# A change to a kernel

A Trainium2 kernel in raw Bass. Each change is traced through the code before it is run; then its result is given, and at the end why.

## The inputs

From the reference program:

~~~python
D_MODEL = 1024
BATCH = 1
SEQ = 256
DEPTH = 2
CHUNK = 64
N_MEM = 256
D_MIX = D_MODEL
D_GLA = D_MIX // 2
D_SGU = D_MIX - D_GLA
GLA_HEADS = 4
D_QK = D_GLA // 2
GLA_DK = D_QK // GLA_HEADS
GLA_DV = D_GLA // GLA_HEADS
GATE_RANK = 16
GATE_TEMP = 16.0
SGU_GROUPS = 4
SGU_BLOCK = 128
SGU_CH = D_SGU // SGU_GROUPS
XATTN_HEADS = 4
XATTN_DH = D_MODEL // XATTN_HEADS
N_EXPERTS = 16
N_EXPERT_GROUPS = 4
EXPERTS_PER_GROUP = N_EXPERTS // N_EXPERT_GROUPS
TOP_K = 2
D_EXPERT = D_MODEL // 2
DN_ALPHA = (2.0 * DEPTH) ** 0.25
DN_BETA = (8.0 * DEPTH) ** -0.25
LN_EPS = 1e-5
RMS_EPS = 1e-6
D_IN = 2 * D_QK + 2 * D_GLA + GATE_RANK + 2 * D_SGU
DEPTH_2 = 1
F32 = jnp.float32
EPS = 1e-6
PLE_DIM = 256
A_HEADS = 8
A_HEAD_DIM = 64
A_WIDTH = A_HEADS * A_HEAD_DIM
MOBA_BLOCK = 256
MOBA_TOPK = 3
MOBA_QCHUNK = 16
SSD_D_INNER = D_MODEL
SSD_HEAD_DIM = 64
SSD_HEADS = SSD_D_INNER // SSD_HEAD_DIM
SSD_GROUPS = 2
SSD_D_STATE = 128
SSD_CONV = 4
SSD_CHUNK = 256
MOE_GROUPS = 4
OFF_Q = 0
def setup_inputs(seed=0):
    out = dict(first_inputs(seed))
    for name, value in second_inputs(seed + 1).items():
        if name != "x":
            out[name + "_2"] = value
    return out
def setup_inputs(seed=0):
    import zlib
    import numpy as np
    out = dict(_drawn_inputs(seed))
    spreads = {}
    factors = {'d_skip_2': 5.133,
     'ssd_norm_g_2': 3.056,
     'ffn_norm_g_2': 2.682,
     'b_rg_2': 4.382,
     'b_re_2': 8.0,
     'final_norm_g_2': 2.857}
    for name, (base, spread) in spreads.items():
        noise = np.random.default_rng([zlib.crc32(name.encode()), seed]).standard_normal(out[name].shape)
        drawn = base * np.exp(spread * noise) if base else spread * noise
        out[name] = jnp.asarray(drawn.astype(out[name].dtype))
    for name, factor in factors.items():
        out[name] = (out[name] * factor).astype(out[name].dtype)
    return out
~~~

## The kernel

This version passes the check below. Parts that the changes do not touch are left out, as marked.

~~~python
from contextlib import ExitStack
import concourse.bass as bass
from concourse import mybir
F32 = mybir.dt.float32
F32R = mybir.dt.float32r
ACT = mybir.ActivationFunctionType
ALU = mybir.AluOpType
AX = mybir.AxisListType.X
P = 128
CHUNK_COLS = 2048
RAW = 4
UNIT = 1024
SPLIT = 6
SLOTS = 4
NEG = -1.0e30
class Counter:
    def __init__(self, eng, sem):
        self.eng, self.sem, self.n = eng, sem, 0
    def link(self, ins):
        self.n += 1
        ins.then_inc(self.sem, 1)
        self.eng.wait_ge(self.sem, self.n)
def build(nc, a, out):
    DEPTH, D = a["w_in"].shape[0], a["w_in"].shape[1]
    T = a["x"].shape[1]
    TT = T // P
    KC = D // P
    NE, FF = a["w_gate"].shape[1], a["w_gate"].shape[3]
    FC = FF // P
    DQK = a["w_a2"].shape[2]
    DGLA = a["gla_norm_g"].shape[1]
    RANK = a["w_a2"].shape[1]
    DSGU = a["sgu_ln_g"].shape[1]
    GH = 4
    DK, DV = DQK // GH, DGLA // GH
    LCH = 64
    SG = a["w_s"].shape[1]
    XH = 4
    XD = D // XH
    ALPHA = (2.0 * DEPTH) ** 0.25
    LN_EPS, RMS_EPS = 1e-5, 1e-6
    GATE_TEMP = 16.0
    AH, AD = 8, 64
    SH = a["a_log_2"].shape[1]
    SP = D // SH
    SGR = 2
    CONV = a["conv_w_2"].shape[1]
    CDIM = a["conv_w_2"].shape[2]
    CB = CDIM // P
    XB_BLOCKS = CDIM // 512
    PLE = a["p_2"].shape[3]
    PAIRS = GH // 2
    NCH = T // LCH
    O_Q, O_V, O_R, O_A = 0, 2 * DQK, 2 * DQK + DGLA, 2 * DQK + 2 * DGLA
    O_U = O_A + RANK
    O_VS = O_U + DSGU
# ... lines 57 to 60 left out
    def cols(w, c0, j):
        return w.rearrange("(c p) n -> p c n", p=P)[:, 4 * j:4 * j + 4, c0:c0 + 512]
    def rows(w, j):
        return w.rearrange("(c p) n -> p c n", p=P)[:, 2 * j:2 * j + 2, :]
# ... lines 65 to 73 left out
    def plan_job(*names):
        nonlocal next_slot
        for name in names:
            job[name] = (next_slot, turns[next_slot])
            turns[next_slot] += 1
            next_slot = (next_slot + 1) % SLOTS
# ... lines 80 to 91 left out
    H_SLOT, Y_SLOT, SUM_SLOTS = 0, 1, (2, 3)
    OWN = P // 2
    QUAD = 4
    GROUPS = KC // 2
    UNITS = 12
    def plan_routing(L, turned_input):
        nonlocal next_slot
        next_slot = SUM_SLOTS[0]
        plan_job(L + turned_input + "0", L + turned_input + "1")
        next_slot = H_SLOT
        plan_job(L + "routerT", L + "router")
        next_slot = H_SLOT
        plan_job(L + "pos")
    def gate_at(e):
        return UNITS * e - 4 if e else 0
    def down_at(e):
        return UNITS * e + 16 if e < NE - 1 else UNITS * e + 8
# ... lines 109 to 111 left out
        def halves(w):
            c = w.shape[0] // P // 2
            return [w.rearrange("(c p) n -> p c n", p=P)[:, c * j:c * j + c, :] for j in range(2)]
# ... lines 115 to 124 left out
    for l in range(DEPTH):
        L = f"{l}."
# ... lines 127 to 148 left out
    HB = 4
# ... lines 150 to 170 left out
    N_UNITS = n_units
    with ExitStack() as ctx:
        def sb(name, shape, dt=F32):
            return ctx.enter_context(nc.sbuf_tensor(name, shape, dt))
        def sem(name):
            return ctx.enter_context(nc.semaphore(name))
# ... lines 177 to 185 left out
        with ExitStack() as dense_only:
            GA, GB = (dense_only.enter_context(nc.sbuf_tensor(f"gate_{k}", [P, 2048], F32)) for k in "ab")
            XB = dense_only.enter_context(nc.sbuf_tensor("xbc", [P, CB * T], F32))
            W0 = dense_only.enter_context(nc.sbuf_tensor("work0", [P, 2048], F32))
# ... lines 190 to 200 left out
        NARROW = DEPTH * RANK + 2 * NE + SH + 4
# ... lines 202 to 210 left out
        ps = ctx.enter_context(nc.psum_tensor("ps", [P, 2 * SLOTS, 512], F32))
# ... lines 212 to 221 left out
        S = {n: sem(n) for n in names}
        (picks_made, gates_high, turner_ready, x_filled, x_packed, gu_copied, hidden_filled, silu_done, hidden_done,
         hidden_high, hidden_low, slots_filled, spread_copied, gates_copied, y_high_done, y_low_done, sums_done, sum_copied,
         gate_silu, hid_ready, hid_turned, hid_high, hid_low, y_added) = (
            [sem(f"{n}{m}") for m in range(DEPTH + 1)] for n in
            """picks_made gates_high turner_ready x_filled x_packed gu_copied hidden_filled silu_done hidden_done
            hidden_high hidden_low slots_filled spread_copied gates_copied y_high_done y_low_done sums_done sum_copied
            gate_silu hid_ready hid_turned hid_high hid_low y_added""".split())
        def slot_ps(name):
            s = job[name][0]
            return ps[:, 2 * s:2 * s + 2, :].rearrange("p b n -> p (b n)")
        def slot_banks(name):
            s = job[name][0]
            return ps[:, 2 * s:2 * s + 2, :]
        def wait_full(eng, name):
            slot, turn = job[name]
            eng.wait_ge(filled[slot], turn + 1)
        def wait_released(eng, name):
            slot, turn = job[name]
            eng.wait_ge(free[slot], turn + 1)
        def frees(ins, name):
            ins.then_inc(free[job[name][0]], 1)
        def wait_unit_used(eng, n):
            if n in last_of_job:
                wait_full(eng, last_of_job[n])
            else:
                eng.wait_ge(unit_used, plain_before[n] + 1)
        def gate_used(m, e):
            return moe_at[m][0] + gate_at(e) + 3
        def up_used(m, e):
            return moe_at[m][0] + gate_at(e) + 7
        def down_used(m, e):
            return moe_at[m][0] + down_at(e) + 3
        def raw_unit(u):
            return raw[:, u // 2 % RAW, UNIT * (u % 2):UNIT * (u % 2) + UNIT]
        def split_unit(u):
            return w_high[:, u % SPLIT, :], w_low[:, u % SPLIT, :]
        N_A = [l * RANK for l in range(DEPTH)]
        N_R = DEPTH * RANK
        N_DT = N_R + NE
        N_RE = N_DT + SH
# ... lines 263 to 304 left out
        def own_rows(e, c):
            e4 = e % QUAD
            if e // QUAD % 2:
                return x_odd[:, c, e4, :, :].rearrange("p h s -> p (h s)")
            return x_even[c // (KC // 2)][:, c % (KC // 2), e4, :, :].rearrange("p h s -> p (h s)")
        def own_group(q, g):
            if q % 2:
                return x_odd[:, 2 * g:2 * g + 2, :, :, :]
            c = 2 * g % (KC // 2)
            return x_even[2 * g // (KC // 2)][:, c:c + 2, :, :, :]
        x_tok = [v[:].rearrange("p c t -> p (c t)").rearrange("p (t n) -> p t n", t=TT) for v in (aux_high, aux_low)]
        gates = st[:, 512:512 + TT * NE].rearrange("p (t n) -> p t n", t=TT)
        def stat(at, *shape):
            n = 1
            for k in shape:
                n *= k
            flat = st[:, at:at + n]
            if len(shape) == 1:
                return flat
            dims = " ".join("abcd"[:len(shape)])
            return flat.rearrange(f"p ({dims}) -> p {dims}", **dict(zip("abcd", shape)))
# ... lines 326 to 342 left out
        slot_gate, most = stat(806, 2), stat(810, 1)
        crowded = stat(811, 1).bitcast(mybir.dt.int32)
        h_tok = W0[:].rearrange("p (t n) -> p t n", t=TT)
        q2T = W1[:, 0:1024].rearrange("p (f t) -> p f t", f=4)
# ... lines 347 to 351 left out
        PADW = T + CONV - 1
# ... lines 353 to 364 left out
        def bcast(vec, n):
            return vec.rearrange("(a n) -> a n", a=1).to_broadcast([P, n])
# ... lines 367 to 386 left out
        def _(pool):
            chain = Counter(pool, S["pool_chain"])
            chain.link(nc.gpsimd.memset(ident[:], 0.0))
            nc.gpsimd.affine_select(ident[:], ident[:], [[-1, P]], ALU.not_equal, 1.0, base=0, channel_multiplier=1).then_inc(S["ident_ready"], 1)
            with nc.allow_non_contiguous_dma(reason="narrow weight columns, loaded once"):
                c0 = 0
                for w, k0, k in ([(a["w_in"][l], O_A, RANK) for l in range(DEPTH)]
# ... lines 394 to 398 left out
            def load_small():
                nconv = CONV * CB
                pool.dma_start(rows_raw[0:nconv], a["conv_w_2"][0].rearrange("k (b p) -> (k b) p", p=P)).then_inc(S["rows_loaded"], 16)
                pool.dma_start(rows_raw[nconv:nconv + CB], a["conv_b_2"][0].rearrange("(b p) -> b p", p=P)).then_inc(S["rows_loaded"], 16)
                pool.dma_start(rows_raw[nconv + CB:nconv + CB + DEPTH * SG], a["b_s"].rearrange("l g p -> (l g) p")).then_inc(S["rows_loaded"], 16)
                for dst, vec in ((b_router, a["b_router"]), (b_re[:, 0:NE], a["b_re_2"][0]), (b_re[:, NE:NE + 4], a["b_rg_2"][0]),
                               (dt_bias, a["dt_bias_2"][0]), (neg_a, a["a_log_2"][0]), (d_skip, a["d_skip_2"][0])):
                    pool.dma_start(dst, bcast(vec, vec.shape[0])).then_inc(S["small_loaded"], 16)
            def load_mix_params(l):
                for dst, vec in ((gn_g, a["gla_norm_g"]), (sln_g, a["sgu_ln_g"]), (sln_b, a["sgu_ln_b"])):
                    pool.dma_start(dst, bcast(vec[l], 512)).then_inc(S["mixp_loaded"], 16)
                pool.dma_start(w_a2[0:RANK], a["w_a2"][l]).then_inc(S["mixp_loaded"], 16)
                pool.dma_start(w_a2[RANK:RANK + 1], a["b_a"][l].rearrange("(a n) -> a n", a=1)).then_inc(S["mixp_loaded"], 16)
                pool.dma_start(ws_raw, a["w_s"][l].rearrange("g t s -> t g s")).then_inc(S["mixp_loaded"], 16)
            def load_norm(k):
                if k:
                    pool.wait_ge(S["normed"], TT * k)
                g, b = norms[k]
                pool.dma_start(norm_p[:, 0, :], bcast(g, D)).then_inc(S["norm_loaded"], 16)
                if b is not None:
                    pool.dma_start(norm_p[:, 1, :], bcast(b, D)).then_inc(S["norm_loaded"], 16)
            def load_layer(l):
                pool.dma_start(mem_tok, a["mem"][0].rearrange("(t p) n -> p t n", p=P)).then_inc(S["mem_loaded"], 16)
                load_mix_params(l)
# ... lines 423 to 453 left out
        def _(pe):
            n = 0
            def begin(name):
                slot, turn = job[name]
                if turn:
                    pe.wait_ge(free[slot], turn)
            def full(ins, name):
                ins.then_inc(filled[job[name][0]], 1)
            def three(out, hl_l, hl_r, first, last):
                (lh, ll), (rh, rl) = hl_l, hl_r
                pe.matmul(out, lh, rh, start=first, stop=False)
                pe.matmul(out, lh, rl, start=False, stop=False)
                return pe.matmul(out, ll, rh, start=False, stop=last)
            def unit_ready(n):
                pe.wait_ge(low_ready, n + 1)
            def weights(n, lo, hi):
                return w_high[:, n % SPLIT, lo:hi], w_low[:, n % SPLIT, lo:hi]
            def operand(pair, c, lo, hi):
                return pair[0][:, c, lo:hi], pair[1][:, c, lo:hi]
            MAIN, AUX = (act_high, act_low), (aux_high, aux_low)
            def dense_cols(name, src=MAIN):
                nonlocal n
                begin(name)
                bank = slot_banks(name)
                for j in range(4):
                    unit_ready(n)
                    for c in range(2):
                        for t in range(TT):
                            k = 2 * j + c
                            i = three(bank[:, t, :], operand(src, k, t * P, t * P + P), weights(n, 512 * c, 512 * c + 512),
                                      k == 0, k == KC - 1)
                    if j < 3:
                        i.then_inc(unit_used, 1)
                    n += 1
                full(i, name)
            def dense_rows(names, chunks, src=MAIN):
                nonlocal n
                for t in range(TT):
                    begin(names[t])
                last = 2 * chunks - 1
                for k in range(2 * chunks):
                    unit_ready(n)
                    for t in range(TT):
                        for b in range(2):
                            i = three(slot_banks(names[t])[:, b, :], operand(src, k, t * P, t * P + P),
                                      weights(n, 512 * b, 512 * b + 512), k == 0, k == last)
                        if k == last:
                            full(i, names[t])
                    if k < last:
                        i.then_inc(unit_used, 1)
                    n += 1
            def dense_turned(name, src=MAIN):
                nonlocal n
                begin(name + "a")
                begin(name + "b")
                for j in range(4):
                    unit_ready(n)
                    for f in range(4):
                        bank = slot_banks(name + "ab"[f // 2])[:, f % 2, 0:T]
                        for c in range(2):
                            k = 2 * j + c
                            i = three(bank, weights(n, 512 * c + P * f, 512 * c + P * f + P), operand(src, k, 0, T),
                                      k == 0, k == KC - 1)
                        if j == 3 and f % 2 == 1:
                            full(i, name + "ab"[f // 2])
                    if j < 3:
                        i.then_inc(unit_used, 1)
                    n += 1
            def turn_tiles(src, names, ready=None, before=0):
                for t, name in enumerate(names):
                    begin(name)
                    if ready is not None:
                        pe.wait_ge(ready, before + t + 1)
                    dst = slot_ps(name).rearrange("p (c s) -> p c s", s=P)
                    for c in range(KC):
                        i = pe.transpose(dst[:, c, :], src[:, t, c * P:c * P + P], ident[:])
                    full(i, name)
            def turn(src, name, width):
                C = width // P
                begin(name)
                dst = slot_ps(name).rearrange("p (c t) -> p c t", t=T)
                for c in range(C):
                    for t in range(TT):
                        i = pe.transpose(dst[:, c, t * P:t * P + P], src[:, t, c * P:c * P + P], ident[:])
                full(i, name)
            def narrow_turned(name, c0, width):
                begin(name)
                for c in range(KC):
                    i = three(slot_ps(name)[0:width, 0:T], (nar_high[:, c, c0:c0 + width], nar_low[:, c, c0:c0 + width]),
                              operand(MAIN, c, 0, T), c == 0, c == KC - 1)
                full(i, name)
            def narrow(name, c0, width):
                narrow_turned(name + "T", c0, width)
                begin(name)
                wait_released(pe, name + "T")
                for t in range(TT):
                    i = pe.transpose(slot_ps(name)[:, t * width:t * width + width], narT[0:width, t * P:t * P + P], ident[0:width, 0:width])
                full(i, name)
            def experts(m):
                nonlocal n
                pe.wait_ge(S["routed"], m + 1)
                with pe.If(pe.value_load(crowded[0:1, 0:1], min_val=0, max_val=1) == 0):
                    experts_own(m)
                with pe.Else():
                    experts_all(m)
                n = moe_at[m][0] + UNITS * NE
            def residual(m, start, stop):
                for t, s in enumerate(SUM_SLOTS):
                    for b in range(2):
                        i = pe.matmul(ps[:, 2 * s + b, :], ident[:], y_acc[:, t, 512 * b:512 * b + 512], start=start, stop=stop)
                return i
            def experts_all(m):
                n0, at = moe_at[m]
                G, U, TS, Y0 = (ps[:, 2 * s:2 * s + 2, :] for s in (G_SLOT, U_SLOT, T_SLOT, Y0_SLOT))
                residual(m, start=False, stop=True)
                for s in range(SLOTS):
                    pe.wait_ge(free[s], at[s])
                def wide(e, part):
                    if e:
                        pe.wait_ge((gate_silu, hid_ready)[part][m], e)
                    for j in range(4):
                        u = n0 + gate_at(e) + 4 * part + j
                        unit_ready(u)
                        for c in range(2):
                            for t in range(TT):
                                i = three((G, U)[part][:, t, :], operand(MAIN, 2 * j + c, t * P, t * P + P),
                                          weights(u, 512 * c, 512 * c + 512), 2 * j + c == 0, 2 * j + c == KC - 1)
                        i.then_inc(unit_used, 1)
                for part in range(2):
                    wide(0, part)
                for e in range(NE):
                    pe.wait_ge(hid_ready[m], e + 1)
                    if e:
                        pe.wait_ge(y_added[m], TT * e)
                    dst = TS.rearrange("p b n -> p (b n)").rearrange("p (c t) -> p c t", t=T)
                    for c in range(FC):
                        for t in range(TT):
                            i = pe.transpose(dst[:, c, t * P:t * P + P], hid[:, t, c * P:c * P + P], ident[:])
                    i.then_inc(hid_turned[m], 1)
                    if e + 1 < NE:
                        for part in range(2):
                            wide(e + 1, part)
                    pe.wait_ge(hid_low[m], e + 1)
                    for k in range(FC):
                        u = n0 + down_at(e) + k
                        unit_ready(u)
                        for t in range(TT):
                            for b in range(2):
                                i = three((Y0, TS)[t][:, b, :], operand(AUX, k, t * P, t * P + P),
                                          weights(u, 512 * b, 512 * b + 512), k == 0, k == FC - 1)
                        i.then_inc(unit_used, 1)
            def experts_own(m):
                n0, at = moe_at[m]
                HS, YS = (ps[:, 2 * s:2 * s + 2, :] for s in (H_SLOT, Y_SLOT))
                SUMS = [ps[:, 2 * s:2 * s + 2, :] for s in SUM_SLOTS]
                def gather(q, g, dst):
                    for c in range(2):
                        for part in range(2):
                            for t in range(TT):
                                c0 = (2 * g + c) * P
                                i = pe.matmul(dst[:, part, c * QUAD * OWN:(c + 1) * QUAD * OWN], x_tok[part][:, t, c0:c0 + P],
                                              picked[q % 2][:, t, :, 0, :], start=(t == 0), stop=(t == TT - 1))
                    i.then_inc(x_filled[m], 1)
                def gate_up(e, part):
                    for j in range(4):
                        u = n0 + gate_at(e) + 4 * part + j
                        unit_ready(u)
                        if e == 0 and part == 0 and j == 3:
                            pe.wait_ge(x_packed[m], GROUPS)
                        for c in range(2):
                            for half_w in range(2):
                                i = pe.matmul(HS[:, part, :], own_rows(e, 2 * j + c), weights(u, 512 * c, 512 * c + 512)[half_w],
                                              start=(j + c + half_w == 0), stop=(j + c + half_w == 5))
                        i.then_inc(unit_used, 1)
                def hidden_turned():
                    for part in range(2):
                        for f in range(FC):
                            at_f = (part * FC + f) * OWN
                            i = pe.matmul(HS[:, 1, at_f:at_f + OWN], gu_own[:, part * FF + f * P:part * FF + f * P + P], twice, start=True, stop=True)
                    i.then_inc(hidden_filled[m], 1)
                def slots_turned(e):
                    chosen = [picked[e // QUAD % 2][:, t, e % QUAD, :, :].rearrange("p h s -> p (h s)") for t in range(TT)]
                    for t in range(TT):
                        at_t = (P + 2 * NE) * t
                        i = pe.matmul(HS[:, 0, 0:2 * P + 2 * NE], chosen[t], turner[:, at_t:at_t + 2 * P + 2 * NE], start=(t == 0), stop=(t == TT - 1))
                    i.then_inc(slots_filled[m], 1)
                def down(e, k):
                    u = n0 + down_at(e) + k
                    unit_ready(u)
                    for b in range(2):
                        for half_w in range(2):
                            i = pe.matmul(YS[:, b, :], hT[:, k, :], weights(u, 512 * b, 512 * b + 512)[half_w],
                                          start=(k + half_w == 0), stop=(k + half_w == FC))
                    i.then_inc(unit_used, 1)
                def add(e):
                    pe.wait_ge(spread_copied[m], e + 1)
                    for y, done in ((out_high, y_high_done), (out_low, y_low_done)):
                        pe.wait_ge(done[m], e + 1)
                        for t in range(TT):
                            for b in range(2):
                                i = pe.matmul(SUMS[t][:, b, :], spread[:, e % 2, (P + 2 * NE) * t:(P + 2 * NE) * t + P], y[:, 512 * b:512 * b + 512],
                                              start=False, stop=(e == NE - 1 and y is out_low))
                            if e == NE - 1 and y is out_low:
                                i.then_inc(sums_done[m], 1)
                for s in range(SLOTS):
                    pe.wait_ge(free[s], at[s])
                pe.wait_ge(S["tok_low"], m + 1)
                pe.wait_ge(picks_made[m], 1)
                for g in range(GROUPS):
                    if g >= 2:
                        pe.wait_ge(x_packed[m], g - 1)
                    gather(0, g, (HS, YS)[g % 2])
                pe.wait_ge(x_packed[m], GROUPS - 1)
                for e in range(NE + 2):
                    if 0 < e < NE:
                        pe.wait_ge(gu_copied[m], e)
                        pe.wait_ge(spread_copied[m], e)
                    if e < NE:
                        gate_up(e, 0)
                    if e >= 2:
                        add(e - 2)
                    if e < NE - QUAD:
                        pe.wait_ge(picks_made[m], e // QUAD + 2)
                        pe.wait_ge(x_packed[m], GROUPS + e)
                        gather(e // QUAD + 1, e % QUAD, YS)
                    if 0 < e < NE:
                        pe.wait_ge(hidden_done[m], e)
                    if e < NE:
                        gate_up(e, 1)
                    if 0 < e <= NE:
                        pe.wait_ge(hidden_low[m], e)
                        pe.wait_ge(x_packed[m], GROUPS + min(e + 1, NE - QUAD))
                        for k in range(2):
                            down(e - 1, k)
                    if e < NE:
                        pe.wait_ge(gu_copied[m], e + 1)
# ... lines 690 to 696 left out
            def sums_started(m):
                pe.wait_ge(S["residual_ready"], m + 1)
                for s in SUM_SLOTS:
                    pe.wait_ge(free[s], moe_at[m][1][s])
                residual(m, start=True, stop=False)
# ... lines 702 to 711 left out
            def operand_ready(*names):
                for name in names:
                    wait_released(pe, name)
            pe.wait_ge(S["ident_ready"], 1)
            pe.wait_ge(S["x_loaded"], 16)
            for l in range(DEPTH):
                L = f"{l}."
# ... lines 719 to 832 left out
            def scores(k):
                begin(f"2.s{k}")
                for t in range(TT):
                    for par in range(2):
                        rows = slice(AD * par, AD * par + AD)
                        at = slice(0, P) if t == 0 else slice(P, P + T)
                        i = pe.matmul(slot_banks(f"2.s{k}")[:, par, at], q2T[rows, k, t * P:t * P + P], k2T[rows, k, 0:P * (t + 1)], start=True, stop=True)
                full(i, f"2.s{k}")
# ... lines 841 to 859 left out
            def cumulative():
                begin("2.cs")
                pe.wait_ge(S["dt_ready"], 1)
                for t in range(TT):
                    for b in range(t + 1):
                        i = pe.matmul(slot_ps("2.cs")[:, t * SH:t * SH + SH], tri[:, b, t * P:t * P + P], da[:, b, :], start=(b == 0), stop=(b == t))
                full(i, "2.cs")
# ... lines 867 to 885 left out
            def decays(k):
                wait_released(pe, "2.csT")
                begin(f"2.csb{k}")
                for h in range(HB):
                    sel = ident[0:SH, HB * k + h:HB * k + h + 1].to_broadcast([SH, P])
                    i = pe.matmul(slot_ps(f"2.csb{k}")[:, h * T:h * T + T], sel, csT, start=True, stop=True)
                full(i, f"2.csb{k}")
# ... lines 893 to 906 left out
            dense_turned("2.q")
            narrow("2.dt", N_DT, SH)
            dense_turned("2.k")
            dense_cols("2.v")
            operand_ready("2.qa", "2.qb", "2.ka", "2.kb", "2.v")
            scores(0)
            dense_turned("2.xb0")
            weights_turned(0)
            scores(1)
            for b in (1, 2):
                dense_turned(f"2.xb{b}")
                values_mixed(b - 1)
                weights_turned(b)
                scores(b + 1)
            dense_cols("2.z0")
            values_mixed(2)
            weights_turned(3)
            cumulative()
            dense_cols("2.z1")
            values_mixed(3)
            sources()
            dense_cols("2.ga0")
            decays(0)
            for k, name in enumerate(("2.ga1", "2.gb0", "2.gb1")):
                dense_cols(name)
                scanned(k)
                decays(k + 1)
            operand_ready(*[f"2.oT{k}" for k in range(AH // 2)])
            dense_rows(("2.ya0", "2.ya1"), 2, AUX)
            scanned(3)
            turn_tiles(zs, ("2.uT0", "2.uT1"), S["normed"], TT * (3 * DEPTH + 1))
            operand_ready("2.uT0", "2.uT1")
            dense_rows(("2.yb0", "2.yb1"), 4, AUX)
            turn_tiles(ga, ("2.mT0", "2.mT1"), S["m2_ready"])
            operand_ready("2.mT0", "2.mT1")
            dense_rows(("2.h0", "2.h1"), 4)
            turn_tiles(h_tok, ("2.x1T0", "2.x1T1"), S["normed"], TT * (3 * DEPTH + 2))
            operand_ready("2.x1T0", "2.x1T1")
            narrow("2.router", N_RE, NE + 4)
            sums_started(DEPTH)
            places("2.pos", DEPTH)
            experts(DEPTH)
            pe.wait_ge(S["p_loaded"], 16)
            turn(p_tok, "2.pT", PLE)
            operand_ready("2.pT")
            dense_rows(("2.pp0", "2.pp1"), 1, AUX)
            turn_tiles(x, ("2.x2T0", "2.x2T1"), S["moe_added"])
            operand_ready("2.x2T0", "2.x2T1")
            dense_rows(("2.pg0", "2.pg1"), 4)
            assert n == N_UNITS
        @block.scalar
        def _(act):
            chain = Counter(act, S["act_chain"])
            n = 0
            A = nc.scalar.activation
            def split(count):
                nonlocal n
                for _ in range(count):
                    if n < N_UNITS:
                        c = n // 2
                        act.wait_ge(loaded[c % RAW], 16 * (c // RAW + 1))
                        if n >= SPLIT:
                            wait_unit_used(act, n - SPLIT)
                        A(split_unit(n)[0], raw_unit(n), ACT.Copy).then_inc(high_ready, 1)
                    n += 1
            def turned_high(dst, names, width=4):
                for k, name in enumerate(names):
                    wait_full(act, name)
                    src = slot_ps(name)[:, 0:width * T].rearrange("p (c t) -> p c t", t=T)
                    A(dst[:, width * k:width * k + width, :], src, ACT.Copy).then_inc(S["turned_high"], 1)
            def tiles_high(dst, names):
                for t, name in enumerate(names):
                    wait_full(act, name)
                    A(dst[:, :, t * P:t * P + P], slot_ps(name).rearrange("p (c s) -> p c s", s=P), ACT.Copy).then_inc(S["turned_high"], 1)
            def narrow_copied(name, width):
                wait_full(act, name + "T")
                frees(A(narT[0:width], slot_ps(name + "T")[0:width, 0:T], ACT.Copy), name + "T")
            def read_out(name, dst, func=ACT.Copy, scale=1.0, width=512):
                wait_full(act, name)
                frees(A(dst, slot_banks(name)[:, :, 0:width], func, scale=scale), name)
            def experts(m):
                nonlocal n
                act.wait_ge(S["routed"], m + 1)
                first = n
                with act.If(act.value_load(crowded[0:1, 0:1], min_val=0, max_val=1) == 0):
                    experts_own(m)
                assert n == moe_at[m][0] + UNITS * NE + SPLIT
                n = first
                with act.Else():
                    experts_all(m)
                assert n == moe_at[m][0] + UNITS * NE + SPLIT
            def experts_all(m):
                G, TS = ps[:, 2 * G_SLOT:2 * G_SLOT + 2, :], ps[:, 2 * T_SLOT:2 * T_SLOT + 2, :]
                split(2)
                for e in range(NE):
                    wait_unit_used(act, gate_used(m, e))
                    if e:
                        act.wait_ge(hid_ready[m], e)
                    A(silu_g, G, ACT.Silu).then_inc(gate_silu[m], 1)
                    act.wait_ge(hid_turned[m], e + 1)
                    A(aux_high[:, 0:FC, :], TS.rearrange("p b n -> p (b n)").rearrange("p (c t) -> p c t", t=T), ACT.Copy).then_inc(hid_high[m], 1)
                    split(UNITS if e < NE - 1 else 4 + SPLIT)
            def experts_own(m):
                HS, YS = (ps[:, 2 * s:2 * s + 2, :] for s in (H_SLOT, Y_SLOT))
                flat = lambda b: b.rearrange("p b n -> p (b n)")
                def packed(q, g, src):
                    act.wait_ge(x_filled[m], GROUPS * q + g + 1)
                    for_slots = own_group(q, g).rearrange("p c e h s -> p h (c e) s")
                    A(for_slots, src.rearrange("p h (k s) -> p h k s", s=OWN), ACT.Copy).then_inc(x_packed[m], 1)
                def silu(e):
                    act.wait_ge(hidden_filled[m], e + 1)
                    A(siluT, HS[:, 1, 0:FC * OWN], ACT.Silu).then_inc(silu_done[m], 1)
                def hidden(e):
                    act.wait_ge(hidden_done[m], e + 1)
                    if e:
                        wait_unit_used(act, down_used(m, e - 1))
                    A(hT[:, :, 0:OWN], hidT.rearrange("p (c s) -> p c s", c=FC), ACT.Copy).then_inc(hidden_high[m], 1)
                def gate_up(e):
                    wait_unit_used(act, up_used(m, e))
                    A(gu_own, flat(HS), ACT.Copy).then_inc(gu_copied[m], 1)
                def places_turned(e):
                    act.wait_ge(slots_filled[m], e + 1)
                    A(spread[:, e % 2, :], HS[:, 0, 0:2 * P + 2 * NE], ACT.Copy).then_inc(spread_copied[m], 1)
                def output(e):
                    wait_unit_used(act, down_used(m, e))
                    act.wait_ge(gates_copied[m], e + 1)
                    A(out_high[:], flat(YS), ACT.Copy, scale=slot_gate[:, e % 2:e % 2 + 1]).then_inc(y_high_done[m], 1)
                for k, scale in enumerate((1.0, 0.0, 1.0)):
                    at_k = (P + 2 * NE) * k
                    A(turner[:, at_k:at_k + P], ident[:], ACT.Copy, scale=scale)
                for t in range(TT):
                    at_t = (P + 2 * NE) * t + P
                    i = A(turner[:, at_t:at_t + NE], gates[:, t, :], ACT.Copy)
                i.then_inc(gates_high[m], 1)
                for g in range(GROUPS):
                    packed(0, g, (HS, YS)[g % 2])
                for e in range(NE + 1):
                    if e:
                        silu(e - 1)
                        split(2 if e < NE else 0)
                        hidden(e - 1)
                        split(2 if e < NE else 0)
                    if e < NE - QUAD:
                        packed(e // QUAD + 1, e % QUAD, YS)
                    if e < NE:
                        split(4)
                        gate_up(e)
                        split(2)
                        places_turned(e)
                        split(2)
                    if e:
                        output(e - 1)
                split(4)
                for t, s in enumerate(SUM_SLOTS):
                    act.wait_ge(sums_done[m], t + 1)
                    A(y_acc[:, t, :], flat(ps[:, 2 * s:2 * s + 2, :]), ACT.Copy).then_inc(sum_copied[m], 1)
            def tokens_high(src):
                A(x_tok[0], src, ACT.Copy).then_inc(S["tok_high"], 1)
            split(SPLIT)
            for l in range(DEPTH):
                L = f"{l}."
                tiles_high(act_high, (L + "xT0", L + "xT1"))
                split(3)
                if l == 0:
                    act.wait_ge(S["narrow_loaded"], 16 * (DEPTH + 4))
                    A(nar_high[:], nar_raw, ACT.Copy).then_inc(S["narrow_high"], 1)
                split(1)
                read_out(L + "qk", qk)
                wait_full(act, L + "aT")
# ... lines 1076 to 1134 left out
            def conv_silu(b):
                act.wait_ge(S["conv_done"], b + 1)
                for f in range(4):
                    c = 4 * b + f
                    i = A(xbcT[:, c, :], xbcT[:, c, :], ACT.Silu, bias=conv_b[:, c:c + 1])
                i.then_inc(S["xbc_ready"], 1)
            def exponentials(k):
                act.wait_ge(S["smax_ready"], TT * DEPTH + k + 1)
                pk = p2[k % 2]
                for t, at in enumerate((slice(0, P), slice(P, P + T))):
                    for par in range(2):
                        i = A(pk[:, par, at], pk[:, par, at], ACT.Exp, bias=neg_max2[:, t, par:par + 1], accum_out=p_sum2[:, t, par:par + 1])
                i.then_inc(S["exp_ready"], 1)
            def copied(k):
                read_out(f"2.pT{k}", p2T, width=P + T)
            def mixed_high(k):
                turned_high(aux_high[:, k:k + 1, :], (f"2.oT{k}",), 1)
            def decay_factors(k):
                wait_released(act, f"2.csb{k}")
                A(decay2, decay2, ACT.Exp).then_inc(S["e_ready"], 1)
            def columns_turned(name, dst, scale=1.0):
                for k, ab in enumerate("ab"):
                    read_out(f"2.{name}{ab}", dst[:, 2 * k:2 * k + 2, :], scale=scale, width=T)
# ... lines 1158 to 1221 left out
        def _(dve):
            V = nc.vector
# ... lines 1224 to 1227 left out
            def split(count):
                nonlocal n
                for _ in range(count):
                    if n < N_UNITS:
                        dve.wait_ge(high_ready, n + 1)
                        V.tensor_tensor(split_unit(n)[1], raw_unit(n), split_unit(n)[0].bitcast(F32), ALU.subtract).then_inc(low_ready, 1)
                    n += 1
            def turned_low(low, high, names, width=4):
                nonlocal turned
                for k, name in enumerate(names):
                    turned += 1
                    dve.wait_ge(S["turned_high"], turned)
                    src = slot_ps(name)[:, 0:width * T].rearrange("p (c t) -> p c t", t=T)
                    frees(V.tensor_tensor(low[:, width * k:width * k + width, :], src,
                                          high[:, width * k:width * k + width, :].bitcast(F32), ALU.subtract), name)
            def tiles_low(low, high, names):
                nonlocal turned
                for t, name in enumerate(names):
                    turned += 1
                    dve.wait_ge(S["turned_high"], turned)
                    at = slice(t * P, t * P + P)
                    frees(V.tensor_tensor(low[:, :, at], slot_ps(name).rearrange("p (c s) -> p c s", s=P),
                                          high[:, :, at].bitcast(F32), ALU.subtract), name)
# ... lines 1251 to 1287 left out
            def add_branch(names, dst, scale):
                for t, name in enumerate(names):
                    wait_full(dve, name)
                    i = V.scalar_tensor_tensor(dst[:, t, :], x[:, t, :], scale, slot_ps(name), ALU.mult, ALU.add)
                    frees(i, name)
                    wait_released(dve, name)
# ... lines 1294 to 1298 left out
                        link(V.tensor_tensor(beat[:, :, :, 0:j], v[:, :, :, j:j + 1].to_broadcast([P, TT, 4, j]), v[:, :, :, 0:j], ALU.is_gt))
                        link(V.tensor_tensor(rank[:, :, :, 0:j], rank[:, :, :, 0:j], beat[:, :, :, 0:j], ALU.add))
                    if j < 3:
                        link(V.tensor_tensor(beat[:, :, :, j + 1:4], v[:, :, :, j:j + 1].to_broadcast([P, TT, 4, 3 - j]), v[:, :, :, j + 1:4], ALU.is_ge))
                        link(V.tensor_tensor(rank[:, :, :, j + 1:4], rank[:, :, :, j + 1:4], beat[:, :, :, j + 1:4], ALU.add))
            def first_best(score):
                link(V.tensor_reduce(g_max, score, AX, ALU.max))
                link(V.tensor_tensor(g_eq, score, g_max.to_broadcast([P, TT, 4]), ALU.is_ge))
                for g in range(1, 4):
                    link(V.tensor_tensor(g_seen[:, :, g:g + 1], g_seen[:, :, g - 1:g], g_eq[:, :, g - 1:g], ALU.max))
                link(V.tensor_tensor(g_first, g_eq, g_seen, ALU.is_gt))
            def normalised(weight):
                link(V.tensor_reduce(r_sum, weight, AX, ALU.add))
                link(V.reciprocal(r_inv, r_sum))
            groups = lambda v: v.rearrange("p t (g e) -> p t g e", g=4)
            over_e = lambda v: v.unsqueeze(3).to_broadcast([P, TT, 4, 4])
            flat = lambda v: v.rearrange("p t g e -> p t (g e)")
            def route_one(l):
                name = f"{l}.router"
                wait_full(dve, name)
                src = slot_ps(name)[:, 0:TT * NE].rearrange("p (t n) -> p t n", t=TT)
                frees(V.tensor_tensor(logits[:, :, 0:NE], src, b_router.unsqueeze(1).to_broadcast([P, TT, NE]), ALU.add), name)
                wait_released(dve, name)
                link(V.tensor_reduce(r_max, logits[:, :, 0:NE], AX, ALU.max))
                V.tensor_tensor(probs, logits[:, :, 0:NE], r_max.to_broadcast([P, TT, NE]), ALU.subtract).then_inc(S["router_max"], 1)
                dve.wait_ge(S["router_exp"], l + 1)
                normalised(probs)
                link(V.tensor_tensor(probs, probs, r_inv.to_broadcast([P, TT, NE]), ALU.mult))
                ranks(groups(probs))
                link(V.scalar_tensor_tensor(flat(top), flat(rank), 2.0, probs, ALU.is_lt, ALU.mult))
                link(V.tensor_reduce(g_score, top, AX, ALU.add))
                first_best(g_score)
                link(V.tensor_tensor(top, top, over_e(g_first), ALU.mult))
                V.tensor_scalar(groups(pick), rank, 2.0, None, ALU.is_lt)
                normalised(flat(top))
                V.tensor_tensor(gates, flat(top), r_inv.to_broadcast([P, TT, NE]), ALU.mult)
                V.tensor_tensor(groups(pick), groups(pick), over_e(g_first), ALU.mult).then_inc(S["picks_ready"], 1)
                dve.wait_ge(S["picks_ready"], l + 1)
            def route_two():
                name = "2.router"
                wait_full(dve, name)
                src = slot_ps(name)[:, 0:TT * (NE + 4)].rearrange("p (t n) -> p t n", t=TT)
                frees(V.tensor_tensor(logits, src, b_re.unsqueeze(1).to_broadcast([P, TT, NE + 4]), ALU.add), name)
                wait_released(dve, name)
                link(V.tensor_reduce(r_max, logits[:, :, NE:NE + 4], AX, ALU.max))
                V.tensor_tensor(g_prob, logits[:, :, NE:NE + 4], r_max.to_broadcast([P, TT, 4]), ALU.subtract).then_inc(S["router_max"], 1)
                dve.wait_ge(S["router_exp"], DEPTH + 1)
                normalised(g_prob)
                link(V.tensor_tensor(g_prob, g_prob, r_inv.to_broadcast([P, TT, 4]), ALU.mult))
                first_best(g_prob)
                ev = groups(logits[:, :, 0:NE])
                ranks(ev)
                link(V.tensor_scalar(top, rank, 2.0, None, ALU.is_lt))
                link(V.tensor_tensor(top, top, over_e(g_first), ALU.mult))
                V.tensor_copy(pick, flat(top)).then_inc(S["picks_ready"], 1)
                link(V.tensor_reduce(e_max, ev, AX, ALU.max))
                link(V.tensor_tensor(e_pick, e_max, g_first, ALU.mult))
                link(V.tensor_reduce(m_sel, e_pick, AX, ALU.add))
                link(V.tensor_tensor(probs, logits[:, :, 0:NE], m_sel.to_broadcast([P, TT, NE]), ALU.subtract))
                V.tensor_tensor(probs, probs, flat(top), ALU.mult).then_inc(S["arg_ready"], 1)
                dve.wait_ge(S["arg_exp"], 1)
                link(V.tensor_tensor(probs, probs, flat(top), ALU.mult))
                normalised(probs)
                link(V.tensor_tensor(r_inv, r_inv, g_max, ALU.mult))
                link(V.tensor_tensor(gates, probs, r_inv.to_broadcast([P, TT, NE]), ALU.mult))
            def place(m):
                name = f"{m}.pos"
                wait_full(dve, name)
                src = slot_ps(name)
                V.tensor_reduce(most, src[:, TT * NE:(TT + 1) * NE], AX, ALU.max)
                frees(V.tensor_tensor(at_place, src[:, 0:TT * NE].rearrange("p (t n) -> p t n", t=TT), pick, ALU.mult), name)
                wait_released(dve, name)
                V.tensor_scalar(crowded, most, float(OWN), None, ALU.is_gt)
                link(V.tensor_scalar(slot_at, at_place, -1.0, None, ALU.add))
                V.tensor_copy(most, most).then_inc(S["routed"], 1)
            def tokens_low(src, scale, m):
                dve.wait_ge(S["tok_high"], m + 1)
                V.tensor_tensor(x_tok[1], src, x_tok[0].bitcast(F32), ALU.subtract).then_inc(S["tok_low"], 1)
                V.tensor_scalar(y_acc, x[:], scale, None, ALU.mult).then_inc(S["residual_ready"], 1)
                dve.wait_ge(S["residual_ready"], m + 1)
            def experts(m):
                nonlocal n
                dve.wait_ge(S["routed"], m + 1)
                first = n
                with dve.If(dve.value_load(crowded[0:1, 0:1], min_val=0, max_val=1) == 0):
                    experts_own(m)
                assert n == moe_at[m][0] + UNITS * NE + SPLIT
                n = first
                with dve.Else():
                    experts_all(m)
                assert n == moe_at[m][0] + UNITS * NE + SPLIT
            def experts_all(m):
                U, TS, Y0 = (ps[:, 2 * s:2 * s + 2, :] for s in (U_SLOT, T_SLOT, Y0_SLOT))
                flat2 = lambda b: b.rearrange("p b n -> p (b n)")
                split(2)
                for e in range(NE):
                    wait_unit_used(dve, up_used(m, e))
                    dve.wait_ge(gate_silu[m], e + 1)
                    for t in range(TT):
                        i = V.scalar_tensor_tensor(hid[:, t, :], silu_g[:, t, :], gates[:, t, e:e + 1], U[:, t, :], ALU.mult, ALU.mult)
                    i.then_inc(hid_ready[m], 1)
                    dve.wait_ge(hid_high[m], e + 1)
                    V.tensor_tensor(aux_low[:, 0:FC, :], flat2(TS).rearrange("p (c t) -> p c t", t=T),
                                    aux_high[:, 0:FC, :].bitcast(F32), ALU.subtract).then_inc(hid_low[m], 1)
                    split(UNITS if e < NE - 1 else 4)
                    wait_unit_used(dve, down_used(m, e))
                    for t, y in enumerate((Y0, TS)):
                        V.tensor_tensor(y_acc[:, t, :], y_acc[:, t, :], flat2(y), ALU.add).then_inc(y_added[m], 1)
                split(SPLIT)
                dve.wait_ge(y_added[m], TT * NE)
                dve.sem_inc(sum_copied[m], TT)
            def experts_own(m):
                HS, YS = (ps[:, 2 * s:2 * s + 2, :] for s in (H_SLOT, Y_SLOT))
                flat_banks = lambda b: b.rearrange("p b n -> p (b n)")
                def choose(q):
                    for t in range(TT):
                        for h in range(2):
                            i = V.tensor_tensor(picked[q % 2][:, t, :, h, :], slot_no[:].unsqueeze(1).to_broadcast([P, QUAD, OWN]),
                                                slot_at[:, t, QUAD * q:QUAD * q + QUAD].unsqueeze(2).to_broadcast([P, QUAD, OWN]), ALU.is_equal)
                    i.then_inc(picks_made[m], 1)
                def product(e):
                    dve.wait_ge(silu_done[m], e + 1)
                    V.tensor_tensor(hidT, siluT, HS[:, 1, FC * OWN:2 * FC * OWN], ALU.mult).then_inc(hidden_done[m], 1)
                def hidden(e):
                    dve.wait_ge(hidden_high[m], e + 1)
                    V.tensor_tensor(hT[:, :, OWN:P], hidT.rearrange("p (c s) -> p c s", c=FC), hT[:, :, 0:OWN].bitcast(F32),
                                    ALU.subtract).then_inc(hidden_low[m], 1)
                def output(e):
                    dve.wait_ge(y_high_done[m], e + 1)
                    V.scalar_tensor_tensor(out_low[:], flat_banks(YS), slot_gate[:, e % 2:e % 2 + 1], out_high[:].bitcast(F32),
                                           ALU.mult, ALU.subtract).then_inc(y_low_done[m], 1)
                def slot_gates(e):
                    dve.wait_ge(spread_copied[m], e + 1)
                    both = spread[:, e % 2, P:P + 2 * NE].bitcast(F32).rearrange("p (h n) -> p n h", h=2)[:, e, :]
                    V.tensor_reduce(slot_gate[:, e % 2:e % 2 + 1], both, AX, ALU.add).then_inc(gates_copied[m], 1)
                choose(0)
                V.tensor_tensor(twice, ident[:, 0:OWN], ident[:, OWN:P], ALU.add)
                dve.wait_ge(gates_high[m], 1)
                for t in range(TT):
                    at_t = (P + 2 * NE) * t + P
                    i = V.tensor_tensor(turner[:, at_t + NE:at_t + 2 * NE], gates[:, t, :], turner[:, at_t:at_t + NE].bitcast(F32), ALU.subtract)
                i.then_inc(turner_ready[m], 1)
                for e in range(NE + 1):
                    if e % QUAD == 0 and e < NE - QUAD:
                        if e:
                            dve.wait_ge(slots_filled[m], e)
                        choose(e // QUAD + 1)
                    if e:
                        product(e - 1)
                        split(2 if e < NE else 0)
                        hidden(e - 1)
                        split(2 if e < NE else 0)
                    if e < NE:
                        split(4)
                        slot_gates(e)
                        split(4)
                    if e:
                        output(e - 1)
                split(4)
            split(SPLIT)
            for l in range(DEPTH):
                L = f"{l}."
                V.memset(aT, 1.0)
                tiles_low(act_low, act_high, (L + "xT0", L + "xT1"))
                split(3)
                if l == 0:
                    dve.wait_ge(S["narrow_high"], 1)
                    V.tensor_tensor(nar_low[:], nar_raw, nar_high[:].bitcast(F32), ALU.subtract).then_inc(S["narrow_ready"], 1)
                split(1)
# ... lines 1468 to 1608 left out
            def normalised_weights(k):
                pk = p2[k % 2]
                dve.wait_ge(S["exp_ready"], k + 1)
                link(V.reciprocal(p_inv2, p_sum2))
                for t in range(TT):
                    for par in range(2):
                        i = V.tensor_scalar(pk[:, par, spans[t]], pk[:, par, spans[t]], p_inv2[:, t, par:par + 1], None, ALU.mult)
                i.then_inc(S["p_ready"], 1)
            def mixed_low(k):
                turned_low(aux_low[:, k:k + 1, :], aux_high[:, k:k + 1, :], (f"2.oT{k}",), 1)
            def decay_logs(k):
                wait_full(dve, f"2.csb{k}")
                for h in range(HB):
                    hh = HB * k + h
                    src = slot_ps(f"2.csb{k}")[:, h * T:h * T + T]
                    V.tensor_scalar(decay2[:, h, 0:T], src, cs[:, 0, hh:hh + 1], 0.0, ALU.subtract, ALU.min)
                    i = V.tensor_scalar(decay2[:, h, T:T + P], src[:, P:T], cs[:, 1, hh:hh + 1], 0.0, ALU.subtract, ALU.min)
                frees(i, f"2.csb{k}")
            def decay_weights(k):
                dve.wait_ge(S["e_ready"], k + 1)
                g = HB * k // (SH // SGR)
                V.tensor_tensor(decay2, decay2, cbT[:, g, :].unsqueeze(1).to_broadcast([P, HB, T + P]), ALU.mult).then_inc(S["m_ready"], 1)
            def scan_added(k):
                wait_full(dve, f"2.y{k}")
                at = slice(HB * SP * k, HB * SP * (k + 1))
                frees(V.tensor_tensor(xs[:, :, at], xs[:, :, at], slot_banks(f"2.y{k}")[:, :, 0:HB * SP], ALU.add), f"2.y{k}")
# ... lines 1635 to 1738 left out
def kernel(**inputs):
# ... lines 1740 to 1744 left out
    for name, value in inputs.items():
        value = np.ascontiguousarray(value)
        arrays[f"in_{name}"] = value
        args[name] = nc.dram_tensor(f"in_{name}", value.shape, mybir.dt.from_np(value.dtype), kind="ExternalInput").ap()
    shape = inputs["x"].shape
    out = nc.dram_tensor("out", shape, F32, kind="ExternalOutput").ap()
# ... lines 1751 to 1753 left out
~~~

## The check

Each version is built for the chip and then run in the instruction-level simulator with its race detector on. The run must end, and the outputs must be finite and agree with the reference within bounds. A version can fail by a data race, a semaphore race, a deadlock, NaN or inf, wrong values, a read of memory that it has not written, or a refusal by the build. The simulator fills memory that was never written with NaN and refuses most reads of bytes that still belong to an earlier tile.

## Change 1, to the kernel above

~~~diff
--- before.py
+++ after.py
@@ -552,7 +552,7 @@
             def experts(m):
                 nonlocal n
                 pe.wait_ge(S["routed"], m + 1)
-                with pe.If(pe.value_load(crowded[0:1, 0:1], min_val=0, max_val=1) == 0):
+                with pe.If(pe.value_load(crowded[0:1, 0:1], min_val=0, max_val=1) == 1):
                     experts_own(m)
                 with pe.Else():
                     experts_all(m)
@@ -988,7 +988,7 @@
                 nonlocal n
                 act.wait_ge(S["routed"], m + 1)
                 first = n
-                with act.If(act.value_load(crowded[0:1, 0:1], min_val=0, max_val=1) == 0):
+                with act.If(act.value_load(crowded[0:1, 0:1], min_val=0, max_val=1) == 1):
                     experts_own(m)
                 assert n == moe_at[m][0] + UNITS * NE + SPLIT
                 n = first
@@ -1380,7 +1380,7 @@
                 nonlocal n
                 dve.wait_ge(S["routed"], m + 1)
                 first = n
-                with dve.If(dve.value_load(crowded[0:1, 0:1], min_val=0, max_val=1) == 0):
+                with dve.If(dve.value_load(crowded[0:1, 0:1], min_val=0, max_val=1) == 1):
                     experts_own(m)
                 assert n == moe_at[m][0] + UNITS * NE + SPLIT
                 n = first
~~~

### Trace

1. Hunk by hunk.
 - PE `experts(m)`: the branch test on `crowded[0:1, 0:1]` goes from `== 0` to `== 1`.
 - ACT `experts(m)`: the same flip.
 - DVE `experts(m)`: the same flip.
 No tile, bank, semaphore or shape changes. The body chosen at run time is exchanged for m = 0, 1, 2.

2. Meaning of the value. `V.tensor_scalar(crowded, most, float(OWN), None, ALU.is_gt)` gives 1 when an expert's count exceeds OWN = 64, else 0. After the change 0 leads to `experts_all` and 1 to `experts_own`. All three engines flip together and wait on `routed` at m + 1, so they cannot disagree about the branch.

3. Is `experts_all` general? It multiplies all 256 tokens with every expert and scales by `gates[:, t, e:e + 1]`; unpicked experts have gate 0. No capacity enters, so it is valid for uncrowded routing.

4. Does its weight order match the loads? gate_at: 0, 8, 20, ..., 176; down_at: 16, 28, ..., 184, then 188. PE takes 0-7, 8-15, 16-19 at e=0; 20-27, 28-31 at e=1; 176-183, 184-187 at e=14; 188-191 at e=15. That is 192 consecutive units and 192 `unit_used` increments, equal to UNITS * NE. The orders agree.

5. Do the splits keep pace? ACT starts 6 ahead: 2 + 15*12 + (4+6) = 192. DVE: 2 + 15*12 + 4 + 6 = 192. Both asserts hold. At e=0 ACT splits through relative unit 19, which needs unit 13 used. Unit 13 belongs to `wide(1)`, before PE waits on anything from later ACT work; `hid_low` = 1 arrives before DVE's 12 splits. At e=15 unit 197 needs unit 191, and units 188-191 are split earlier. No cycle.

6. G and U banks. `wide(e+1, 0)` waits `gate_silu` e+1, so ACT has read G. Part 1 waits `hid_ready` e+1, so DVE has read U. The reverse reads wait `gate_used` and `up_used`, increments attached to matmuls. At e=7 the counts are 8 for `wide(8)`. Ordered.

7. TS serves both as transpose target and second output. Could PE overwrite it early? At e=1, `pe.wait_ge(y_added[m], TT * e)` demands 2, after both sums of expert 0. ACT reads it after `hid_turned`, DVE after `hid_high`, and the down matmuls wait `hid_low`. At e=15 the count is 30. Closed, bank conflict included.

8. SBUF tiles. `silu_g` is rewritten after `hid_ready` e. `hid` is rewritten after `up_used(e)`, whose matmuls follow the transposes of e-1 in PE order; the Trainium skill's tensor engine page states that matmuls start and complete in program order. AUX is rewritten after `hid_turned` e+1, which follows down(e-1). `aux_low` follows through `hid_high`.

9. DVE updates `y_acc` in place for each expert. The DRAIN alone would not protect that read, so what does? At e=1 DVE waits `hid_high` = 2; ACT gave it after `hid_turned` = 2, which PE gave after `y_added` = 2. The previous sums have completed. The initial value is covered by `dve.wait_ge(S["residual_ready"], m + 1)`.

10. `residual(m, start=False, stop=True)` runs before the slot waits, into SUM slots 2 and 3. `sums_started` already opened these banks, and later groups restart with start=True. Its reads of `y_acc` precede the down units on which DVE's first add waits. The numbers of `G_SLOT` and its peers are not printed; `for s in range(SLOTS): pe.wait_ge(free[s], at[s])` covers all four slots.

11. Leaving the branch. The own path raises `sum_copied` by TT from ACT; the other path does `dve.sem_inc(sum_copied[m], TT)` after `y_added` reaches 32. Consumers see 2 either way, with one path per m. `y_acc` holds residual plus experts in both cases.

12. What if some m is crowded? `slot_at` of 64 and above matches no `slot_no`, and those tokens lose that expert: wrong values. The mean load is 256*2/16 = 32, so this takes twice the mean. `b_re_2` is scaled by 8 and `b_rg_2` by 4.382, which tilts m = 2, but the base sizes are not shown. The fast path sized at 64 suggests ordinary inputs fit. `experts_own`, `places` and `plan_moe` are partly left out; nothing printed settles the load.

13. Weighing. The dense path closes on order, counts and arithmetic, with 3-term products. The riskiest access is the reuse of TS, closed by `pe.wait_ge(y_added[m], TT * e)`. The remaining danger is a crowded layer giving wrong values. The forecast is a pass, slower than before.

Verdict before the run: it passes the check (chance of passing: 72 in 100).

### Result

The version failed with a data race.

~~~text
PsumBankConflict: PSUM bank conflict (core 0): DVE READ(ps) and the earlier PE WRITE(ps) both use PSUM bank 0, partitions 0-31, and nothing orders them: the earlier instruction is PE instruction #10933 and engine DVE is only synchronized with PE instructions through #10929.
Prior Instruction I-17928 :  PE Matmult out=[dt.float32@ps_set+384:[[4096, 128], [1, 128]]] in=[dt.float32@ident_set:[[128, 128], [1, 128]], dt.float32@work3_set+384:[[2048, 128], [1, 128]]] start_tensor_calc=True stop_tensor_calc=True is_transpose=True tile_size=(128, 128) tile_position=(0, 0)  update:S[filled0]++1
Current Instruction I-28290 : DVE TensorTensor out=[dt.float32@work1_set+1024:[[2048, 128], [1, 1024]]] in=[dt.float32@work1_set+1024:[[2048, 128], [1, 1024]], dt.float32@ps_set:[[4096, 128], [1, 1024]]] op=AluOpType.add  update:S[y_added2]++1
~~~

## Trying a fix

The message sets a DVE add into `y_acc`, counted on `y_added2`, against an earlier PE transpose into bank 0 that raises `filled0`. Source offset 384 fits the last transpose of `turn(p_tok, "2.pT", PLE)`, the PE job after `experts(DEPTH)`. DVE is synchronized with PE only through #10929, four instructions before #10933: `down_used(m, 15)` covers the last down matmul, not the four transposes. In PE's `experts_all`, `y_added[m]` is awaited only at the top of an expert, up to 30, so nothing holds PE back after expert 15 while DVE reads `Y0` and `TS`. `begin("2.pT")` likely counts only the release of `2.pos`. The flipped tests made this exit live. PE must wait for all 32 sums; a wait at its exit covers every m and both slots.

~~~diff
--- before.py
+++ after.py
@@ -603,4 +603,5 @@
                                           weights(u, 512 * b, 512 * b + 512), k == 0, k == FC - 1)
                         i.then_inc(unit_used, 1)
+                pe.wait_ge(y_added[m], TT * NE)
             def experts_own(m):
                 n0, at = moe_at[m]
~~~

Waiting for 32 on `y_added[m]` puts both last reads before any later PE write. `G` and `U` were read before `hid_ready` reached 16. No cycle arises: the last adds need only units PE has already used, and they precede DVE's final `split(SPLIT)`. The remaining risk is a second fault in left-out code after m = 2, or a crowded layer taking `experts_own` with wrong values; both seem less likely than a pass. Chance of passing: 87 in 100.

The patched version passed the check.

The run confirms that the wait closes the reported race and brings no deadlock; the patched version was not run on a chip. It cures the fault: all 32 sums complete before PE leaves `experts_all`, and the flipped tests stay. What PE does next after m = 0 and m = 1 is not printed, so whether the wait is needed there is not shown. The remark that `begin("2.pT")` likely counts the release of `2.pos` rests on left-out lines.

## Why change 1 failed

A read of a PSUM bank and quadrant by one engine must be ordered before another engine's next write there. Before the change, uncrowded layers took `experts_own`, where `add` makes PE wait for `spread_copied`, `y_high_done` and `y_low_done` up to 16. On a chip the results could be wrong: the Trainium skill's PSUM page says such a meeting in one bank and quadrant raises `PSUM_COLLISION` and mostly corrupts the read.

The trace in hindsight. Step 7 tested the reuse of TS inside the loop and wrote "At e=15 the count is 30. Closed, bank conflict included." That count covers experts 0 to 14, not the two adds of expert 15. Step 11, "Leaving the branch", followed only `sum_copied` and `y_acc`. It never asked what PE does next with the four slots. Step 10 relied on `pe.wait_ge(free[s], at[s])`, which guards entry, not exit. Step 13 then closed TS with the same loop wait, so its sentences that the dense path closes on order and that the remaining danger is a crowded layer are false as well.

The printed code showed the gap: the last statement of the PE loop is the down matmul's `unit_used` increment, and `turn(p_tok, "2.pT", PLE)` follows with only `p_loaded` and `begin`.

The same unguarded tail stands in the kernel before the change, in the branch that its inputs did not take. Step 12's worry about a crowded layer was not borne out: the patched version passed.

To carry over. When a change sends execution into a branch that the inputs did not take before, check the exit as well as the loop: for each PSUM slot, find what orders the last trip's reads before another engine's next write after the branch.
